# A change to a kernel

A Trainium2 kernel in Tile. Each change is traced through the code before it is run; then its result is given, and at the end why.

## The inputs

From the reference program:

~~~python
D_MODEL = 1024
BATCH = 1
SEQ = 512
DEPTH = 1
RWKV_HEAD_DIM = 64
RWKV_HEADS = D_MODEL // (2 * RWKV_HEAD_DIM)
RWKV_WIDTH = RWKV_HEADS * RWKV_HEAD_DIM
DECAY_LORA = 64
ICLR_LORA = 64
GATE_LORA = 128
GN_EPS = 64e-5
N_DIR = 2
DA_HEAD_DIM = 64
DA_HEADS = D_MODEL // (4 * DA_HEAD_DIM)
DA_V_DIM = 2 * DA_HEAD_DIM
DA_QK_WIDTH = DA_HEADS * 2 * DA_HEAD_DIM
DA_V_WIDTH = DA_HEADS * DA_V_DIM
SUBLN_EPS = 1e-5
Q_BLOCK = 128
ROPE_THETA = 500000.0
ROPE_DIM = DA_HEAD_DIM // 4
D_FF = 4 * D_MODEL
PLE_DIM = 256
N_BRANCH = 2
RMS_EPS = 1e-6
RWKV_COLS = 3 * RWKV_WIDTH + N_DIR * DECAY_LORA + N_DIR * ICLR_LORA + GATE_LORA
DA_COLS = 2 * DA_QK_WIDTH + DA_V_WIDTH
GATE_COLS = N_BRANCH * D_MODEL
IN_COLS = RWKV_COLS + DA_COLS + GATE_COLS
CTX_LEN = 256
GRID_W = 64
RET_HEADS = 4
RET_DK = 128
RET_DV = 128
RET_CHUNK = 128
RET_W = RET_HEADS * RET_DV
RET_SCALE = RET_DK ** -0.5
ATT_HEADS = 8
ATT_KV_HEADS = 2
ATT_GROUP = ATT_HEADS // ATT_KV_HEADS
ATT_HD = 64
EPS = 1e-6
def setup_inputs(seed=0):
    out = dict(first_inputs(seed))
    for name, value in second_inputs(seed + 1).items():
        if name != "x":
            out[name + "_2"] = value
    return out
def setup_inputs(seed=0):
    import zlib
    import numpy as np
    out = dict(_drawn_inputs(seed))
    spreads = {}
    factors = {'rwkv_w2': 8.0,
     'rwkv_a2': 7.043,
     'rwkv_k_k': 4.258,
     'rwkv_k_a': 3.56,
     'rwkv_ln_w': 4.355,
     'rwkv_ln_b': 8.0,
     'da_lk1': 5.232,
     'da_lq2': 5.833,
     'da_lk2': 8.0,
     'da_subln_w': 2.758,
     'norm_ple': 8.0,
     'c_ctx_2': 3.975,
     'norm1_g_2': 8.0,
     'norm2_g_2': 22.745,
     'ret_gn_g_2': 8.0,
     'q_norm_g_2': 8.0,
     'k_norm_g_2': 8.0,
     'final_norm_g_2': 7.596}
    for name, (base, spread) in spreads.items():
        noise = np.random.default_rng([zlib.crc32(name.encode()), seed]).standard_normal(out[name].shape)
        drawn = base * np.exp(spread * noise) if base else spread * noise
        out[name] = jnp.asarray(drawn.astype(out[name].dtype))
    for name, factor in factors.items():
        out[name] = (out[name] * factor).astype(out[name].dtype)
    return out
~~~

## The kernel

This version passes the check below. Parts that the changes do not touch are left out, as marked.

~~~python
import math
from contextlib import ExitStack
import numpy as np
import concourse.bass as bass
import concourse.tile as tile
from concourse import mybir
F32 = mybir.dt.float32
F32R = mybir.dt.float32r
AF = mybir.ActivationFunctionType
ALU = mybir.AluOpType
AX = mybir.AxisListType
P = 128
NT = 512
KT = 8
NC = 256
CH = 64
NCH = NT // CH
# ... lines 18 to 23 stand in the diff
    return np.ascontiguousarray(w.reshape(k // P, P, m // P, P).transpose(2, 1, 0, 3).reshape(m // P, P, k))
def _group(a, g):
    n, p, f = a.shape
    return np.ascontiguousarray(a.reshape(n // g, g, p, f).transpose(0, 2, 1, 3).reshape(n // g, p, g * f))
def _tm(w, g):
    k, m = w.shape
    return np.ascontiguousarray(w.reshape(k // (P * g), g, P, m).transpose(0, 2, 1, 3).reshape(k // (P * g), P, g * m))
def _cols(v):
    return np.ascontiguousarray(np.asarray(v).reshape(-1, P).T)
def _act(x):
    t, d = x.shape
    return np.ascontiguousarray(x.T.reshape(d // P, P, t).transpose(1, 0, 2))
def _half(v):
    return np.ascontiguousarray(np.concatenate([v, v]).reshape(P, 1))
def _params(a):
    rep = lambda v: np.ascontiguousarray(np.broadcast_to(np.asarray(v).reshape(1, -1), (P, np.asarray(v).size)))
    return [
        ("nmix", _cols(a["norm_mix"][0])), ("nffn", _cols(a["norm_ffn"][0])), ("nple", _cols(a["norm_ple"][0])),
        ("nfin", _cols(a["norm_final"])), ("mup", _cols(a["shift_mu_prev"][0])), ("mun", _cols(a["shift_mu_next"][0])),
        ("w0", _cols(a["rwkv_w0"][0].reshape(-1))), ("a0", _cols(a["rwkv_a0"][0].reshape(-1))),
        ("k_k", _cols(a["rwkv_k_k"][0])), ("k_a", _cols(a["rwkv_k_a"][0])), ("r_k", _cols(a["rwkv_r_k"][0].reshape(-1))),
# ... lines 45 to 62 left out
def _consts():
# ... lines 64 to 67 left out
    mask = np.concatenate([(s < t), (s <= t)], 1).astype(f4)
    blk = (np.arange(P)[:, None] // 64 == np.arange(P)[None, :] // 64).astype(f4)
    cen = ident - blk / f4(64)
# ... lines 71 to 80 left out
    das = np.zeros((64, NT), f4)
# ... lines 82 to 92 left out
    rope = np.stack([np.concatenate([dac, dac]), np.concatenate([das, das]), rec, res, atc, ats], 1)
# ... lines 94 to 132 left out
class Kern:
    def __init__(self, nc, tc, io, dbg=None):
        self.nc, self.tc, self.io, self.dbg = nc, tc, io, dbg
        self.lo_turn = 0
    def pool(self, es, name, bufs=1, space=None):
        kw = {} if space is None else {"space": space}
        return es.enter_context(self.tc.tile_pool(name=name, bufs=bufs, reuse_waits="tile", **kw))
    def psum(self, es, name, bufs):
        return es.enter_context(self.tc.tile_pool(name=name, bufs=bufs, space=bass.MemoryType.PSUM, reuse_waits="tile"))
# ... lines 142 to 144 left out
    def setup(self, es):
# ... lines 146 to 151 left out
        self.ident, self.mask = small[:, 0:128], small[:, 128:256]
        self.blk, self.cen, self.scan = small[:, 256:384], small[:, 384:512], small[:, 512:1024]
        self.sel = small[:, 256:384:64]
        ones = self.ones = cp.tile([P, P], F32, name="ones")
        nc.gpsimd.memset(ones, 1.0)
        eps = cp.tile([P, 4], F32, name="eps")
        for i, e in enumerate((1e-6, 64e-5, 1e-5, 0.0)):
            nc.gpsimd.memset(eps[:, i:i + 1], e)
        self.e6, self.egn, self.e5, self.e0 = (eps[:, i:i + 1] for i in range(4))
# ... lines 161 to 175 stand in the diff
        eng.tensor_tensor(out=lo_t[:, :n], in0=raw[:, :n], in1=hi[:, :n].bitcast(F32), op=SUB)
        return hi, lo_t
    def split(self, hi, lo, src, ehi=None, elo=None):
        nc = self.nc
        if ehi is nc.vector:
            nc.vector.tensor_copy(hi, src)
        else:
            nc.scalar.activation(out=hi, in_=src, func=AF.Copy)
        (elo or nc.vector).tensor_tensor(out=lo, in0=src, in1=hi.bitcast(F32), op=SUB)
    def mm3(self, out, terms, start=True, stop=True, **kw):
        mm = self.nc.tensor.matmul
        n = len(terms)
        for i, (ah, al, bh, bl) in enumerate(terms):
            mm(out=out, lhsT=ah, rhs=bh, start=start and i == 0, stop=False, **kw)
            mm(out=out, lhsT=ah, rhs=bl, start=False, stop=False, **kw)
            mm(out=out, lhsT=al, rhs=bh, start=False, stop=stop and i == n - 1, **kw)
    def tok_sums(self, ps, sq, sel, ntok=NT):
        for tt in range(ntok // P):
            self.nc.tensor.matmul(out=ps[:, tt, :], lhsT=sq[:, tt * P:(tt + 1) * P], rhs=sel, start=True, stop=True)
    def tok_bcast(self, ps, r, n, ntok=NT, pool=None):
        nc, q = self.nc, ntok // P
        if n > 1:
            wide = pool.tile([P, q, n, P // n], F32, name="wide", bufs=1)
            nc.scalar.activation(out=wide, in_=r.unsqueeze(3).to_broadcast([P, q, n, P // n]), func=AF.Copy)
        for tt in range(q):
            src = r[:, tt, 0:1].to_broadcast([P, P]) if n == 1 else wide[:, tt].rearrange("p a b -> p (a b)")
            nc.tensor.transpose(ps[:, tt * P:(tt + 1) * P], src, self.ident)
    def rsqrt(self, out, ps, scale, eps):
        self.nc.scalar.activation(out=out, in_=ps, func=AF.Sqrt, bias=eps, scale=scale)
        self.nc.vector.reciprocal(out=out, in_=out)
    def norm_first(self, es, xpool):
        nc = self.nc
        self.xT = xpool.tile([P, KT, NT], F32, name="xT")
        for k in range(0, KT, 2):
            nc.sync.dma_start(out=self.xT[:, k:k + 2], in_=self.io["xT"][:, k:k + 2])
    def gained(self, hi, lo, x, g, k):
# ... lines 212 to 225 stand in the diff
        rB = self.rB = A.tile([P, NT], F32, name="rB")
        r1 = self.r1 = A.tile([P, 4, 1], F32, name="r1")
# ... lines 228 to 240 stand in the diff
                for k in range(KT):
                    x = self.xT[:, k]
                    sq = T2.tile([P, NT], F32, name="t2") if k else acc
                    nc.scalar.activation(out=sq, in_=x, func=AF.Square)
# ... lines 245 to 308 stand in the diff
        self.tok_sums(pst, sq, self.sel)
        rk = R.tile([P, 4, 2], F32, name="rk", bufs=2)
# ... lines 311 to 345 stand in the diff
            pi = t2()
            nc.scalar.activation(out=pi, in_=cum, func=AF.Exp, scale=-1.0)
            pi = chunks(pi)
# ... lines 349 to 359 stand in the diff
            b = t2()
# ... lines 361 to 472 stand in the diff
                    nc.vector.tensor_tensor(out=za, in0=psz, in1=Z, op=ADD)
# ... lines 474 to 486 stand in the diff
        nc.vector.tensor_tensor(out=y, in0=flat(Y[0]), in1=yb, op=ADD)
        sq = t2()
        nc.scalar.activation(out=sq, in_=y, func=AF.Square)
        pst = ps_tp.tile([P, 4, 2], F32, name="tp")
# ... lines 491 to 513 stand in the diff
            nc.sync.dma_start(out=self.io["dbg_yg"][pr], in_=y)
    def swapped(self, T2, z, n):
        zs = T2.tile([P, NT], F32, name="zs", bufs=2)
        for g in range(0, P, 2 * n):
# ... lines 518 to 526 stand in the diff
        return z
    def stack_q(self, pool, q, bufs=2):
        out = []
        for i in range(2):
            own, oth = slice(64 * i, 64 * i + 64), slice(64 - 64 * i, 128 - 64 * i)
            t = pool.tile([P, NT], F32R, name="qs%d" % i, bufs=bufs)
            self.nc.scalar.activation(out=t[own], in_=q[own], func=AF.Copy)
            self.nc.vector.tensor_tensor(out=t[oth], in0=q[own], in1=t[own].bitcast(F32), op=SUB)
            out.append(t)
        return out
    def tm_proj(self, banks, w, ntt, hi, lo, n=512, lo_eng=None):
        io = self.io[w]
        per = io.shape[2] // n
        for c in range(io.shape[0]):
            whi, wlo = self.wload(io[c], lo=lo_eng)
            for j in range(per):
                k = c * per + j
                ws = slice(j * n, (j + 1) * n)
                for tt in range(ntt):
                    ts = slice(tt * P, (tt + 1) * P)
                    self.mm3(banks[tt], [(hi[:, k, ts], lo[:, k, ts], whi[:, ws], wlo[:, ws])],
                             start=k == 0, stop=k == KT - 1)
    def scores(self, ps, qs, i, kd, kl, qt, cols):
        mm = self.nc.tensor.matmul
# ... lines 551 to 554 left out
    def mixer_out(self):
        nc, io = self.nc, self.io
        with ExitStack() as es:
            B = self.pool(es, "B")
# ... lines 559 to 563 left out
            bank = lambda pool, name: pool.tile([P, NT], F32, name=name)
            rope = B.tile([P, 2, NT], F32, name="rope")
            nc.sync.dma_start(out=rope, in_=io["c_rope"][:, 0:2])
            for i in range(2):
                nc.vector.tensor_tensor(out=rope[:, i], in0=rope[:, i], in1=self.rB, op=MUL)
            lam = B.tile([P, 4], F32, name="lam")
            nc.vector.tensor_tensor(out=lam[0:64, 0:2], in0=self.p("lq1", 0, 2)[0:64], in1=self.p("lk1", 0, 2)[0:64], op=MUL)
            pl = ps_tp.tile([P, 2], F32, name="tp")
            nc.tensor.matmul(out=pl, lhsT=self.ones[0:64], rhs=lam[0:64, 0:2], start=True, stop=True)
# ... lines 573 to 577 left out
            vb = [ps_sc.tile([P, 2, NT], F32, name="sc") for _ in range(2)]
            vb = [vb[0][:, 0], vb[0][:, 1], vb[1][:, 0], vb[1][:, 1]]
            self.tm_proj(vb, "w_dav", 4, self.ghi, self.glo)
            for tt in range(4):
                nc.scalar.activation(out=v[:, tt], in_=vb[tt], func=AF.Copy, scale=self.r1[:, tt])
            o = [B.tile([P, NT], F32, name="o%d" % h) for h in range(4)]
            rs4 = B.tile([P, 4, 4], F32, name="rs4")
            pso4 = None
            full = [slice(0, NT)]
# ... lines 587 to 598 stand in the diff
                kl = B.tile([P, NT], F32R, name="kl", bufs=2)
                for i in range(2):
                    own, oth = slice(64 * i, 64 * i + 64), slice(64 - 64 * i, 128 - 64 * i)
                    t = B.tile([P, NT], F32R, name="kd%d" % i, bufs=2)
                    nc.scalar.activation(out=t[own], in_=k[own], func=AF.Copy)
                    nc.scalar.activation(out=t[oth], in_=k[own], func=AF.Copy)
                    nc.vector.tensor_tensor(out=kl[own], in0=k[own], in1=t[own].bitcast(F32), op=SUB)
                    kd.append(t)
                pT = B.tile([P, 4, NT], F32, name="pT", bufs=2)
                for qt in range(4):
                    sc = ps_sc.tile([P, 2, NT], F32, name="sc")
                    for i in range(2):
                        self.scores(sc[:, i], qs[i], i, kd[i], kl, qt, full)
                    st = T2.tile([P, 6], F32, name="st", bufs=3)
                    nc.vector.tensor_reduce(out=st[:, 0:2], in_=sc, axis=AX.X, op=MAX)
                    nc.vector.tensor_scalar(out=st[:, 2:4], in0=st[:, 0:2], scalar1=-0.125, scalar2=None, op0=MUL)
                    pr = [T2.tile([P, NT], F32, name="pr", bufs=4) for _ in range(2)]
                    for i in range(2):
                        nc.scalar.activation(out=pr[i], in_=sc[:, i], func=AF.Exp, scale=0.125, bias=st[:, 2 + i:3 + i],
                                             accum_out=st[:, 4 + i:5 + i])
# ... lines 619 to 622 left out
                    tp = ps_tp.tile([P, 4, P], F32, name="tp")
# ... lines 624 to 632 left out
                pst = ps_tp.tile([P, 4, 1], F32, name="tp")
# ... lines 634 to 638 left out
            for h in range(4):
                psb = bank(ps_tp, "tp")
# ... lines 641 to 644 left out
    def merge(self):
        nc, io = self.nc, self.io
        with ExitStack() as es:
# ... lines 648 to 657 left out
            for m2 in range(4):
                wr = self.wload(io["w_ro"][m2])
                wd = self.wload(io["w_do"][m2], lo=nc.vector)
                for j in range(2):
                    m = 2 * m2 + j
                    acc = []
                    for (whi, wlo), xh, xl, g in ((wr, yhi, ylo, m), (wd, self.dhi, self.dlo, 8 + m)):
                        ps = ps_mm.tile([P, NT], F32, name="mm")
# ... lines 666 to 678 left out
    def residual(self, w, hi, lo, ps_mm, evac, T2, gain):
        for m in range(KT):
            ps = ps_mm.tile([P, NT], F32, name="mm")
            whi, wlo = self.wload(self.io[w][m])
# ... lines 683 to 693 left out
    def rms_bcast(self, ps_tp, r):
        pst = ps_tp.tile([P, 4, 1], F32, name="tp")
        self.tok_sums(pst, self.acc, self.ones[:, 0:1])
        self.rsqrt(r, pst, 1.0 / 1024, self.e6)
        psb = ps_tp.tile([P, NT], F32, name="tp")
        self.tok_bcast(psb, r, 1)
        return psb
    def ffn(self, w1, w2, ps_mm, H, T2, evac, side=None):
        nc, io = self.nc, self.io
        hid = []
        def up(q):
            hh = [H.tile([P, KT, NT], F32R, name=n, bufs=2) for n in ("hhi", "hlo")]
            for j in range(KT):
                ps = ps_mm.tile([P, NT], F32, name="mm")
                whi, wlo = self.wload(io[w1][q * KT + j])
# ... lines 709 to 718 left out
        def down(q):
            hi, lo = hid[q]
            for m in range(KT):
                ps = ps_mm.tile([P, NT], F32, name="mm")
                whi, wlo = self.wload(io[w2][q, m])
# ... lines 724 to 732 left out
    def block1_tail(self, side):
        nc, io, xT = self.nc, self.io, self.xT
        with ExitStack() as es:
# ... lines 736 to 743 left out
            pst = ps_tp.tile([P, 4, 1], F32, name="tp")
# ... lines 745 to 747 left out
            psb = ps_tp.tile([P, NT], F32, name="tp")
# ... lines 749 to 760 left out
        nc, io, xT, r = self.nc, self.io, self.xT, self.r1
# ... lines 762 to 777 left out
                pp = ps_mm.tile([P, NT], F32, name="mm")
# ... lines 779 to 781 left out
                ps = ps_mm.tile([P, NT], F32, name="mm")
# ... lines 783 to 793 left out
    def modulation(self, G):
        nc, io = self.nc, self.io
# ... lines 796 to 802 left out
        def side(es):
            Q = self.pool(es, "Q")
            def work():
                cb = Q.tile([P, 2, 1024], F32, name="cb")
                nc.sync.dma_start(out=cb, in_=io["cvec"].partition_broadcast(P))
                for i in range(2):
                    th = Q.tile([P, 1024], F32, name="wm", bufs=2)
# ... lines 810 to 854 left out
    def context_input(self, Q):
        nc, io = self.nc, self.io
# ... lines 857 to 860 left out
        acc = Q.tile([P, NC], F32, name="cacc")
# ... lines 862 to 869 left out
        pst = self.ps_side.tile([P, 2, 1], F32, name="tp")
# ... lines 871 to 873 left out
        psb = self.ps_side.tile([P, NC], F32, name="tp")
        self.tok_bcast(psb, r, 1, NC)
        rB = Q.tile([P, NC], F32, name="crB")
# ... lines 877 to 890 left out
    def block2(self):
        nc, io, xT = self.nc, self.io, self.xT
        with ExitStack() as es:
            B = self.pool(es, "B2")
# ... lines 895 to 900 left out
            st = B.tile([P, 4, 2], F32, name="st")
            pst = ps_tp.tile([P, 4, 2], F32, name="tp")
# ... lines 903 to 921 left out
            with ExitStack() as e2:
                kv = self.context(B, ps_sc, ps_tp, ps_mm)
                A = self.pool(e2, "A2")
# ... lines 925 to 956 left out
        nc, io = self.nc, self.io
# ... lines 958 to 975 left out
                ps = ps_tp.tile([P, 2, P], F32, name="tp")
# ... lines 977 to 985 left out
                ps = ps_mm.tile([P, NC], F32, name="mm")
# ... lines 987 to 1000 left out
    def attention2(self, A, ckv, ps_mm, ps_sc, ps_tp, mhi, mlo, bank):
        nc, io = self.nc, self.io
        NK = NT + NC
        rope = A.tile([P, 2, NT], F32, name="rope2")
        nc.sync.dma_start(out=rope, in_=io["c_rope"][:, 4:6])
        pst = A.tile([P, 6, 4, 2], F32, name="pst")
# ... lines 1007 to 1020 left out
            p2 = ps_tp.tile([P, n // P, 2], F32, name="tp")
# ... lines 1022 to 1024 left out
        ps = bank(ps_mm, "mm")
# ... lines 1026 to 1028 left out
        for vt, ks in ((vl, slice(0, 4)), (ckv[1], slice(4, 6))):
            n = ks.stop - ks.start
            p2 = ps_tp.tile([P, n, P], F32, name="tp")
# ... lines 1032 to 1035 left out
        kd = [A.tile([P, NK], F32R, name="kd2%d" % i) for i in range(2)]
        kl = [A.tile([P, NK], F32R, name="kl2%d" % i) for i in range(2)]
        for i, cs in ((0, slice(0, NT)), (5, slice(NT, NK))):
# ... lines 1039 to 1041 left out
            psb = ps_tp.tile([P, n], F32, name="tp")
# ... lines 1043 to 1072 left out
                        tp = ps_tp.tile([P, 3, P], F32, name="tp")
# ... lines 1074 to 1082 left out
    def retention2(self, es, ps_mm, ps_sc, ps_tp, mhi, mlo, bank):
        nc, io = self.nc, self.io
        A = T2 = self.pool(es, "R2")
        rope = A.tile([P, 2, NT], F32, name="rope3")
# ... lines 1087 to 1140 left out
            pst = ps_tp.tile([P, 4, 1], F32, name="tp")
# ... lines 1142 to 1174 left out
def kernel(**inputs):
# ... lines 1176 to 1179 left out
    io = {n: nc.dram_tensor(n, v.shape, F32, kind="ExternalInput").ap() for n, v in arrays.items()}
    io["out"] = nc.dram_tensor("out", (P, KT, NT), F32, kind="ExternalOutput").ap()
# ... lines 1182 to 1186 left out
~~~

## The check

Each version is built for the chip and then run in the instruction-level simulator with its race detector on. The run must end, and the outputs must be finite and agree with the reference within bounds. A version can fail by a data race, a semaphore race, a deadlock, NaN or inf, wrong values, a read of memory that it has not written, or a refusal by the build. The simulator fills memory that was never written with NaN and refuses most reads of bytes that still belong to an earlier tile. Tile gives a tile its slot at its first write; tiles of one tag take their slots in the order in which the code first writes them, while other ready work may be reordered; a deadlock over slots is found when the kernel is built. The race detector takes semaphore waits and drains, with what follows from them, as order. Queue order serves between TensorE's matmuls and transposes, except in the row-tile case below; on another engine it does not order a compute instruction's write after an earlier compute instruction's read, whatever the distance. It also counts as data races, when nothing orders them, two engines on one PSUM bank and 32-partition quadrant, reads included; two matmuls from different row tiles of one tiling mode into one bank and quadrant; and two Pool instructions in which different Q7 cores both read or both write the same 16 partitions, the cores being counted from each operand's start partition. A wait on an engine's compute instruction covers its earlier compute instructions. Most reads of SBUF or PSUM bytes last written under another tensor's name are refused, padding included.

## Change 1, to the kernel above

~~~diff
--- before.py
+++ after.py
@@ -18,6 +18,8 @@
 LAMBDA_INIT = 0.8 - 0.6 * math.exp(-0.3 * 0)
 KAPPA = 0.5 * math.exp(-0.5)
 RET_SCALE = 128 ** -0.5
+H0, H1 = slice(0, 64), slice(64, 128)
+RING_A = (3, 3, 3)
 MUL, ADD, SUB, MAX = ALU.mult, ALU.add, ALU.subtract, ALU.max
 def _fm(w):
     k, m = w.shape
@@ -161,15 +163,16 @@
     def p(self, name, i=0, n=1):
         o, w = PRM_O[name]
         return self.prm[:, o + i:o + i + n]
-    def open_ring(self, es, raw, hi, lo):
+    def open_ring(self, es, raw, hi, lo, width=1024):
+        self.wwidth = width
         self.raw = self.pool(es, "raw", raw)
         self.whi = self.pool(es, "whi", hi)
         self.wlo = self.pool(es, "wlo", lo)
     def wload(self, src, n=1024, lo=None):
         nc = self.nc
-        raw = self.raw.tile([P, 1024], F32, name="raw")
-        hi = self.whi.tile([P, 1024], F32R, name="whi")
-        lo_t = self.wlo.tile([P, 1024], F32R, name="wlo")
+        raw = self.raw.tile([P, self.wwidth], F32, name="raw")
+        hi = self.whi.tile([P, self.wwidth], F32R, name="whi")
+        lo_t = self.wlo.tile([P, self.wwidth], F32R, name="wlo")
         nc.sync.dma_start(out=raw[:, :n], in_=src)
         nc.scalar.activation(out=hi[:, :n], in_=raw[:, :n], func=AF.Copy)
         eng = lo or nc.gpsimd
@@ -212,14 +215,19 @@
         self.nc.scalar.activation(out=hi, in_=x, func=AF.Copy, scale=g)
         self.nc.vector.scalar_tensor_tensor(out=lo, in0=x, scalar=g, in1=hi.bitcast(F32), op0=MUL, op1=SUB)
     def proj(self, ps, t, w="w_in"):
-        hi, lo = self.wload(self.io[w][t])
-        self.mm3(ps, [(hi[:, k * P:(k + 1) * P], lo[:, k * P:(k + 1) * P], self.ghi[:, k], self.glo[:, k])
-                      for k in range(KT)])
+        n = self.wwidth
+        for c in range(0, 1024, n):
+            hi, lo = self.wload(self.io[w][t, :, c:c + n], n)
+            k0 = c // P
+            for j in range(n // P):
+                k, js = k0 + j, slice(j * P, (j + 1) * P)
+                self.mm3(ps, [(hi[:, js], lo[:, js], self.ghi[:, k], self.glo[:, k])], start=k == 0, stop=k == KT - 1)
     def phase_a(self, outer, A):
         nc, io = self.nc, self.io
         dram = outer.enter_context(self.tc.tile_pool(name="dram", bufs=1, space=bass.MemoryType.DRAM))
         self.yg = dram.tile([4, P, NT], F32, name="yg")
         self.gates = dram.tile([16, P, NT], F32, name="gates")
+        self.daz = dram.tile([8, P, NT], F32, name="daz")
         self.hc = dram.tile([P, KT, NC], F32, name="hc")
         self.ghi = A.tile([P, KT, NT], F32R, name="ghi")
         self.glo = A.tile([P, KT, NT], F32R, name="glo")
@@ -228,13 +236,12 @@
         acc = self.acc = A.tile([P, NT], F32, name="acc")
         with ExitStack() as es:
             A = self.pool(es, "A1")
-            ps_mm = self.psum(es, "mm", 2)
-            ps_tp = self.psum(es, "tp", 2)
-            ps_ch = self.psum(es, "ch", 2)
-            ps_y = self.psum(es, "y", 1)
-            T2 = self.pool(es, "t2", 5)
-            self.open_ring(es, 2, 2, 2)
-            bank = lambda pool, name, dt=F32: pool.tile([P, NT], dt, name=name)
+            self.ps_mm = self.psum(es, "mm", 2)
+            self.ps_tp = self.psum(es, "tp", 2)
+            self.ps_ch = self.psum(es, "ch", 2)
+            self.ps_y = self.psum(es, "y", 1)
+            T2 = self.T2 = self.pool(es, "t2", 5)
+            self.open_ring(es, *RING_A, 512)
             with ExitStack() as e2:
                 X = self.pool(e2, "X")
                 self.norm_first(e2, X)
@@ -245,64 +252,94 @@
                     if k:
                         nc.gpsimd.tensor_tensor(out=acc, in0=acc, in1=sq, op=ADD)
                     self.gained(self.ghi[:, k], self.glo[:, k], x, self.p("nmix", k), k)
-            pst = ps_tp.tile([P, 4, 1], F32, name="tp")
-            self.tok_sums(pst, acc, self.ones[:, 0:1])
-            self.rsqrt(r1, pst, 1.0 / 1024, self.e6)
-            psb = bank(ps_tp, "tp")
-            self.tok_bcast(psb, r1, 1)
+            psb = self.rms_bcast(self.ps_tp, r1)
             nc.vector.tensor_copy(rB, psb)
-            muc = A.tile([P, 15], F32, name="muc")
+            muc = self.muc = A.tile([P, 15], F32, name="muc")
             nc.vector.tensor_tensor(out=muc, in0=self.p("mup", 0, 15), in1=self.p("mun", 0, 15), op=ADD)
             nc.vector.tensor_scalar(out=muc, in0=muc, scalar1=-1.0, scalar2=1.0, op0=MUL, op1=ADD)
-            half = A.tile([P, 24], F32, name="half")
+            half = self.half = A.tile([P, 24], F32, name="half")
             nc.vector.tensor_scalar(out=half[:, 0:16], in0=self.p("w0", 0, 16), scalar1=0.5, scalar2=None, op0=MUL)
             nc.vector.tensor_scalar(out=half[:, 16:20], in0=self.p("k_a", 0, 4), scalar1=0.5, scalar2=None, op0=MUL)
             nc.vector.tensor_scalar(out=half[:, 20:24], in0=self.p("k_a", 0, 4), scalar1=-0.5, scalar2=1.0, op0=MUL, op1=ADD)
-            lora = A.tile([P, 3, 512], F32, name="lora")
+            lora = self.lora = A.tile([P, 3, 512], F32, name="lora")
             for i, n in enumerate(("w_w2", "w_a2", "w_g2")):
                 nc.scalar.dma_start(out=lora[:, i], in_=io[n])
-            def shifted(t, out):
-                ps = bank(ps_mm, "mm")
-                self.proj(ps, t)
-                u = T2.tile([P, NT + 2], F32, name="u", bufs=2)
-                nc.gpsimd.memset(u[:, 0:NT + 2:NT + 1], 0.0)
-                nc.vector.tensor_tensor(out=u[:, 1:NT + 1], in0=ps, in1=rB, op=MUL)
-                a = T2.tile([P, NT], F32, name="t2")
-                nc.scalar.activation(out=a, in_=u[:, 1:NT + 1], func=AF.Copy, scale=muc[:, t:t + 1])
-                nc.vector.scalar_tensor_tensor(out=a, in0=u[:, 0:NT], scalar=self.p("mup", t), in1=a, op0=MUL, op1=ADD)
-                nc.vector.scalar_tensor_tensor(out=out, in0=u[:, 2:NT + 2], scalar=self.p("mun", t), in1=a, op0=MUL, op1=ADD)
-            th = A.tile([P, NT], F32, name="th")
-            ad = A.tile([P, NT], F32, name="ad")
-            sg = A.tile([P, NT], F32, name="sg")
-            shifted(12, th)
+            th = self.th = A.tile([P, NT], F32, name="th")
+            ad = self.ad = A.tile([P, NT], F32, name="ad")
+            sg = self.sg = A.tile([P, NT], F32, name="sg")
+            self.shifted(12, th)
             nc.scalar.activation(out=th, in_=th, func=AF.Tanh)
-            shifted(13, ad)
-            R = self.pool(es, "R")
+            self.shifted(13, ad)
+            self.R = self.pool(es, "R")
+            gates = iter([("g", t) for t in range(16)])
+            das = iter([("d", t) for t in range(8)])
+            st = [dict() for _ in range(4)]
+            for _ in self.prep(0, st[0]):
+                pass
             for pr in range(4):
-                self.rwkv_pair(pr, es, A, R, T2, ps_mm, ps_tp, ps_ch, ps_y, shifted, th, ad, sg, lora, half, bank)
-            for t in range(16):
-                ps = bank(ps_mm, "mm")
-                self.proj(ps, 27 + t)
-                z = T2.tile([P, NT], F32, name="gz", bufs=2)
-                nc.vector.tensor_tensor(out=z, in0=ps, in1=rB, op=MUL)
-                nc.scalar.activation(out=z, in_=z, func=AF.Tanh, scale=0.5)
-                nc.sync.dma_start(out=self.gates[t], in_=z)
-    def rwkv_pair(self, pr, es, A, R, T2, ps_mm, ps_tp, ps_ch, ps_y, shifted, th, ad, sg, lora, half, bank):
-        nc = self.nc
-        t2 = lambda name="t2": T2.tile([P, NT], F32, name=name)
+                nxt = self.prep(pr + 1, st[pr + 1]) if pr < 3 else iter(())
+                self.weave(self.solve(pr, st[pr]), nxt, das, 2, 3)
+                self.weave(self.chain(pr, st[pr]), nxt, gates, 4, 2)
+                for _ in nxt:
+                    pass
+                self.finish(pr, st[pr])
+            for it in (das, gates):
+                for j in it:
+                    self.filler(j)
+    def weave(self, main, nxt, jobs, njobs, every):
+        n = 0
+        for i, _ in enumerate(main):
+            next(nxt, None)
+            if i % every == every - 1 and n < njobs:
+                self.filler(next(jobs, None))
+                n += 1
+        while n < njobs:
+            self.filler(next(jobs, None))
+            n += 1
+    def filler(self, job):
+        if job is None:
+            return
+        nc, T2 = self.nc, self.T2
+        kind, t = job
+        ps = self.ps_mm.tile([P, NT], F32, name="mm")
+        z = T2.tile([P, NT], F32, name="gz", bufs=1)
+        if kind == "g":
+            self.proj(ps, 27 + t)
+            nc.vector.tensor_tensor(out=z, in0=ps, in1=self.rB, op=MUL)
+            nc.scalar.activation(out=z, in_=z, func=AF.Tanh, scale=0.5)
+            nc.sync.dma_start(out=self.gates[t], in_=z)
+        else:
+            self.proj(ps, 15 + t)
+            nc.scalar.activation(out=z, in_=ps, func=AF.Copy)
+            nc.sync.dma_start(out=self.daz[t], in_=z)
+    def shifted(self, t, out):
+        nc, T2 = self.nc, self.T2
+        ps = self.ps_mm.tile([P, NT], F32, name="mm")
+        self.proj(ps, t)
+        u = T2.tile([P, NT + 2], F32, name="u", bufs=1)
+        nc.gpsimd.memset(u[:, 0:NT + 2:NT + 1], 0.0)
+        nc.vector.tensor_tensor(out=u[:, 1:NT + 1], in0=ps, in1=self.rB, op=MUL)
+        a = T2.tile([P, NT], F32, name="t2")
+        nc.scalar.activation(out=a, in_=u[:, 1:NT + 1], func=AF.Copy, scale=self.muc[:, t:t + 1])
+        nc.vector.scalar_tensor_tensor(out=a, in0=u[:, 0:NT], scalar=self.p("mup", t), in1=a, op0=MUL, op1=ADD)
+        nc.vector.scalar_tensor_tensor(out=out, in0=u[:, 2:NT + 2], scalar=self.p("mun", t), in1=a, op0=MUL, op1=ADD)
+    def shifted_gate(self):
+        nc, sg = self.nc, self.sg
+        self.shifted(14, sg)
+        nc.scalar.activation(out=sg, in_=sg, func=AF.Tanh, scale=0.5)
+        nc.vector.tensor_scalar(out=sg, in0=sg, scalar1=0.5, scalar2=0.5, op0=MUL, op1=ADD)
+    def t2(self):
+        return self.T2.tile([P, NT], F32, name="t2")
+    def prep(self, pr, o):
+        nc, R, T2, lora, half = self.nc, self.R, self.T2, self.lora, self.half
+        ps_tp, ps_mm, t2 = self.ps_tp, self.ps_mm, self.t2
         chunks = lambda ap: ap.rearrange("p (c t) -> p c t", t=CH)
-        half0, half1 = slice(0, 64), slice(64, 128)
-        kt = R.tile([P, NT], F32, name="kt", bufs=1)
-        rt = R.tile([P, NT], F32, name="rt", bufs=2)
-        vt = R.tile([P, NT], F32, name="vt", bufs=2)
-        kk = R.tile([P, NT], F32, name="kk", bufs=1)
-        shifted(4 + pr, kt)
-        shifted(0 + pr, rt)
-        shifted(8 + pr, vt)
-        if pr == 0:
-            shifted(14, sg)
-            nc.scalar.activation(out=sg, in_=sg, func=AF.Tanh, scale=0.5)
-            nc.vector.tensor_scalar(out=sg, in0=sg, scalar1=0.5, scalar2=0.5, op0=MUL, op1=ADD)
+        kt = R.tile([P, NT], F32, name="kt")
+        rt = R.tile([P, NT], F32, name="rt")
+        vt = R.tile([P, NT], F32, name="vt")
+        kk = R.tile([P, NT], F32, name="kk")
+        self.shifted(4 + pr, kt)
+        yield
         sq = t2()
         nc.scalar.activation(out=sq, in_=kt, func=AF.Square, scale=self.p("k_k", pr))
         pst = ps_tp.tile([P, 4, 2], F32, name="tp")
@@ -311,35 +348,31 @@
         nc.scalar.activation(out=rk, in_=pst, func=AF.Sqrt, bias=self.e0)
         nc.vector.tensor_scalar(out=rk, in0=rk, scalar1=1e-12, scalar2=None, op0=MAX)
         nc.vector.reciprocal(out=rk, in_=rk)
-        psb = bank(ps_tp, "tp")
+        self.shifted(0 + pr, rt)
+        yield
+        psb = ps_tp.tile([P, NT], F32, name="tp")
         self.tok_bcast(psb, rk, 2, pool=T2)
         nc.vector.scalar_tensor_tensor(out=kk, in0=kt, scalar=self.p("k_k", pr), in1=psb, op0=MUL, op1=MUL)
-        W = [R.tile([P, 2, 4, 2, CH], F32, name="W", bufs=3) for _ in range(2)]
-        QR, G, BT, PC, kd = [], [], [], [], []
+        self.shifted(8 + pr, vt)
+        yield
+        W = o["W"] = [R.tile([P, 2, 4, 2, CH], F32, name="W", bufs=3) for _ in range(2)]
+        QR, GQ, GR, BT, PC, kd = [o.setdefault(n, []) for n in ("QR", "GQ", "GR", "BT", "PC", "kd")]
         for d in range(2):
             rev = (lambda ap: ap[:, ::-1]) if d else (lambda ap: ap)
-            if d:
-                vd = T2.tile([P, NT], F32, name="vrev", bufs=1)
-                nc.vector.tensor_copy(vd, rev(vt))
-            else:
-                vd = vt
-            psv = ps_tp.tile([P, NCH, CH], F32, name="tp")
-            for c in range(NCH):
-                cs = slice(c * CH, (c + 1) * CH)
-                nc.tensor.matmul(out=psv[half1, c], lhsT=vd[half0, cs], rhs=self.cen[half0, half0], start=True, stop=True)
-                nc.tensor.matmul(out=psv[half0, c], lhsT=vd[half1, cs], rhs=self.cen[half1, half1], start=True, stop=True)
-            for j in range(2):
-                nc.scalar.activation(out=W[j][half1, d, :, 0], in_=psv[half1, 4 * j:4 * j + 4], func=AF.Copy)
-                nc.scalar.activation(out=W[j][half0, d, :, 1], in_=psv[half0, 4 * j:4 * j + 4], func=AF.Copy)
             ds_ = slice(d * 64, d * 64 + 64)
             ms = slice(pr * P, (pr + 1) * P)
-            psw = bank(ps_mm, "mm")
-            nc.tensor.matmul(out=psw, lhsT=lora[ds_, 0, ms], rhs=rev(th[ds_]), start=True, stop=True)
+            psw = ps_mm.tile([P, NT], F32, name="mm")
+            nc.tensor.matmul(out=psw, lhsT=lora[ds_, 0, ms], rhs=rev(self.th[ds_]), start=True, stop=True)
             lw = t2()
             nc.scalar.activation(out=lw, in_=psw, func=AF.Tanh, scale=0.5, bias=half[:, 4 * d + pr:4 * d + pr + 1])
             nc.vector.tensor_scalar(out=lw, in0=lw, scalar1=-KAPPA, scalar2=-KAPPA, op0=MUL, op1=ADD)
             cum = t2()
             nc.vector.tensor_tensor_scan(out=cum, data0=self.scan, data1=lw, initial=0.0, op0=MUL, op1=ADD)
+            psa = ps_mm.tile([P, NT], F32, name="mm")
+            nc.tensor.matmul(out=psa, lhsT=lora[ds_, 1, ms], rhs=rev(self.ad[ds_]), start=True, stop=True)
+            ta = t2()
+            nc.scalar.activation(out=ta, in_=psa, func=AF.Tanh, scale=0.5, bias=half[:, 8 + 4 * d + pr:9 + 4 * d + pr])
+            yield
             pb = T2.tile([P, NCH, CH + 1], F32, name="pb", bufs=1)
             nc.gpsimd.memset(pb[:, :, 0], 1.0)
             nc.scalar.activation(out=pb[:, :, 1:], in_=chunks(cum), func=AF.Exp)
@@ -349,11 +382,7 @@
             pc = R.tile([P, NCH], F32, name="pc", bufs=4)
             nc.gpsimd.tensor_copy(pc, pb[:, :, CH])
             PC.append(pc)
-            psa = bank(ps_mm, "mm")
-            nc.tensor.matmul(out=psa, lhsT=lora[ds_, 1, ms], rhs=rev(ad[ds_]), start=True, stop=True)
-            ta = t2()
-            nc.scalar.activation(out=ta, in_=psa, func=AF.Tanh, scale=0.5, bias=half[:, 8 + 4 * d + pr:9 + 4 * d + pr])
-            qr = R.tile([P, NCH, P], F32, name="QR", bufs=3)
+            qr = R.tile([P, NCH, P], F32, name="QR", bufs=4)
             nc.gpsimd.tensor_tensor(out=qr[:, :, 0:CH], in0=chunks(rev(kk)), in1=pb[:, :, 0:CH], op=MUL)
             nc.gpsimd.tensor_tensor(out=qr[:, :, CH:], in0=chunks(rev(rt)), in1=pb[:, :, 1:], op=MUL)
             QR.append(qr)
@@ -361,112 +390,149 @@
             nc.vector.scalar_tensor_tensor(out=b, in0=ta, scalar=1.0, in1=rev(kk), op0=ADD, op1=MUL)
             nc.vector.tensor_scalar(out=ta, in0=ta, scalar1=half[:, 16 + pr:17 + pr], scalar2=half[:, 20 + pr:21 + pr],
                                     op0=MUL, op1=ADD)
-            kd_ = R.tile([P, NT], F32, name="kd", bufs=2)
+            kd_ = R.tile([P, NT], F32, name="kd%d" % d)
             nc.gpsimd.tensor_tensor(out=kd_, in0=ta, in1=rev(kt), op=MUL)
             kd.append(kd_)
-            bk = R.tile([P, NCH, P], F32, name="BK", bufs=2)
-            for h, (bc, kc) in ((half0, (0, CH)), (half1, (CH, 0))):
-                nc.vector.scalar_tensor_tensor(out=bk[h, :, bc:bc + CH], in0=chunks(b)[h], scalar=0.5, in1=pi[h],
-                                               op0=MUL, op1=MUL)
+            bk = R.tile([P, NCH, P], F32, name="BK")
+            for h, (bc, kc) in ((H0, (0, CH)), (H1, (CH, 0))):
+                nc.vector.scalar_tensor_tensor(out=bk[h, :, bc:bc + CH], in0=chunks(b)[h], scalar=0.5, in1=pi[h], op0=MUL, op1=MUL)
                 nc.vector.tensor_tensor(out=bk[h, :, kc:kc + CH], in0=chunks(kd_)[h], in1=pi[h], op=MUL)
-            g = R.tile([P, NCH, 2, P], F32, name="G", bufs=3)
-            bt = [R.tile([P, 4, P], F32, name="BT", bufs=4) for _ in range(2)]
+            yield
+            gq = R.tile([P, NCH, 2, CH], F32, name="GQ", bufs=2)
+            gr = R.tile([P, NCH, 2, CH], F32, name="GR", bufs=4)
+            GQ.append(gq)
+            GR.append(gr)
             for c in range(0, NCH, 4):
                 psg = [ps_tp.tile([P, 4, P], F32, name="tp") for _ in range(2)]
                 for j in range(4):
-                    for par, h in enumerate((half0, half1)):
+                    for par, h in enumerate((H0, H1)):
                         nc.tensor.matmul(out=psg[par][:, j], lhsT=bk[h, c + j], rhs=qr[h, c + j], start=True, stop=True)
                 for par in range(2):
-                    nc.vector.tensor_tensor(out=g[:, c:c + 4, par], in0=psg[par],
-                                            in1=self.mask.unsqueeze(1).to_broadcast([P, 4, P]), op=MUL)
+                    for g, cs in ((gq, slice(0, CH)), (gr, slice(CH, P))):
+                        nc.vector.tensor_tensor(out=g[:, c:c + 4, par], in0=psg[par][:, :, cs],
+                                                in1=self.mask[:, cs].unsqueeze(1).to_broadcast([P, 4, CH]), op=MUL)
+                yield
+            bt = R.tile([P, NCH, P], F32, name="BT", bufs=4)
             for c in range(0, NCH, 4):
                 pst = ps_tp.tile([P, 4, P], F32, name="tp")
                 for j in range(4):
                     nc.tensor.transpose(pst[:, j], bk[:, c + j], self.ident)
-                nc.scalar.activation(out=bt[c // 4], in_=pst, func=AF.Copy)
-            G.append(g)
+                nc.scalar.activation(out=bt[:, c:c + 4], in_=pst, func=AF.Copy)
             BT.append(bt)
-        dg = R.tile([P, 32, 32], F32, name="S4", bufs=3)
+            yield
+            if d:
+                vd = T2.tile([P, NT], F32, name="vrev", bufs=1)
+                nc.vector.tensor_copy(vd, rev(vt))
+            else:
+                vd = vt
+            psv = ps_tp.tile([P, NCH, CH], F32, name="tp")
+            for c in range(NCH):
+                cs = slice(c * CH, (c + 1) * CH)
+                nc.tensor.matmul(out=psv[H1, c], lhsT=vd[H0, cs], rhs=self.cen[H0, H0], start=True, stop=True)
+                nc.tensor.matmul(out=psv[H0, c], lhsT=vd[H1, cs], rhs=self.cen[H1, H1], start=True, stop=True)
+            for j in range(2):
+                nc.scalar.activation(out=W[j][H1, d, :, 0], in_=psv[H1, 4 * j:4 * j + 4], func=AF.Copy)
+                nc.scalar.activation(out=W[j][H0, d, :, 1], in_=psv[H0, 4 * j:4 * j + 4], func=AF.Copy)
+            yield
+        b0, b1 = kd
+        nc.gpsimd.tensor_tensor(out=b0, in0=b0, in1=rt, op=MUL)
+        nc.gpsimd.tensor_tensor(out=b1, in0=b1, in1=rt[:, ::-1], op=MUL)
+        bs = t2()
+        nc.gpsimd.tensor_tensor(out=bs, in0=b0, in1=b1[:, ::-1], op=ADD)
+        br = R.tile([P, P], F32, name="br")
+        nc.vector.tensor_scalar(out=br, in0=self.blk, scalar1=self.p("r_k", pr), scalar2=None, op0=MUL)
+        psb = ps_mm.tile([P, NT], F32, name="mm")
+        nc.tensor.matmul(out=psb, lhsT=br, rhs=bs, start=True, stop=True)
+        bv = o["bv"] = R.tile([P, NT], F32, name="bv", bufs=2)
+        nc.vector.tensor_tensor(out=bv, in0=psb, in1=vt, op=MUL)
+        yield
+    def solve(self, pr, o):
+        nc, R, ps_tp, t2 = self.nc, self.R, self.ps_tp, self.t2
+        GQ = o["GQ"]
+        s4 = lambda: R.tile([P, 32, 32], F32, name="S4", bufs=3)
+        dg = s4()
         nc.gpsimd.memset(dg[:, 16:], 0.0)
         for d in range(2):
             for par in range(2):
                 for bl in range(2):
                     qs = slice(par * 64 + bl * 32, par * 64 + bl * 32 + 32)
-                    nc.scalar.activation(out=dg[qs, d * 8:d * 8 + 8], in_=G[d][qs, :, par, bl * 32:bl * 32 + 32], func=AF.Copy)
-        L = R.tile([P, 32, 32], F32, name="S4", bufs=3)
+                    nc.scalar.activation(out=dg[qs, d * 8:d * 8 + 8], in_=GQ[d][qs, :, par, bl * 32:bl * 32 + 32], func=AF.Copy)
+        L = s4()
         nc.vector.transpose(out=L, in_=dg.rearrange("p u t -> p t u"))
-        T = R.tile([P, 32, 32], F32, name="S4", bufs=3)
+        T = s4()
         nc.gpsimd.memset(T, 0.0)
         nc.gpsimd.memset(T.rearrange("p a b -> p (a b)")[:, 0:1024:33], 1.0)
+        mv = o["mv"] = []
+        rows = (H0, H1)
+        for j in range(2):
+            psm = ps_tp.tile([P, 4, 2, CH], F32, name="tp")
+            for i in range(4):
+                for d in range(2):
+                    for par in range(2):
+                        r, q = rows[par], rows[1 - par]
+                        nc.tensor.matmul(out=psm[r, i, d], lhsT=GQ[d][q, 4 * j + i, par], rhs=o["W"][j][q, d, i, par],
+                                         start=True, stop=True)
+            mv.append(R.tile([P, 4, 2, CH], F32, name="mv", bufs=2))
+            nc.scalar.activation(out=mv[j], in_=psm, func=AF.Copy)
         for j in range(31):
             n, m = 31 - j, j + 1
-            tmp = R.tile([P, 1024], F32, name="S4", bufs=3)
+            tmp = s4().rearrange("p a b -> p (a b)")
             tv = tmp[:, :n * m].rearrange("p (a b) -> p a b", b=m)
             nc.vector.tensor_tensor(out=tv, in0=L[:, j + 1:, j:j + 1].to_broadcast([P, n, m]),
                                     in1=T[:, j:j + 1, 0:m].to_broadcast([P, n, m]), op=MUL)
             nc.vector.tensor_tensor(out=T[:, j + 1:, 0:m], in0=T[:, j + 1:, 0:m], in1=tv, op=SUB)
-        tn = R.tile([P, 32, 32], F32, name="S4", bufs=3)
+            if j % 4 == 3:
+                yield
+        tn, td = s4(), s4()
         nc.vector.transpose(out=tn.rearrange("p u i -> p i u"), in_=T.rearrange("p t i -> p i t"))
-        td = R.tile([P, 32, 32], F32, name="S4", bufs=3)
         nc.vector.transpose(out=td.rearrange("p u t -> p t u"), in_=T)
-        TT = R.tile([P, 16, CH], F32, name="TT", bufs=1)
+        TT = o["TT"] = R.tile([P, 16, CH], F32, name="TT", bufs=2)
         ys = t2().rearrange("p (u i) -> p u i", i=32)
         psy = ps_tp.tile([P, 16, 32], F32, name="tp")
-        for par in range(2):
-            q0, q1 = slice(par * 64, par * 64 + 32), slice(par * 64 + 32, par * 64 + 64)
+        quads = [(slice(q, q + 32), slice(q + 32, q + 64), q // 64) for q in (0, 64)]
+        for q0, q1, par in quads:
             nc.gpsimd.memset(TT[q1, :, 0:32], 0.0)
             nc.scalar.activation(out=TT[q0, :, 0:32], in_=td[q0, 0:16], func=AF.Copy)
             nc.scalar.activation(out=TT[q1, :, 32:], in_=td[q1, 0:16], func=AF.Copy)
             for u in range(16):
-                nc.tensor.matmul(out=psy[q1, u], lhsT=G[u // 8][q0, u % 8, par, 32:64], rhs=tn[q0, u], start=True, stop=True,
+                nc.tensor.matmul(out=psy[q1, u], lhsT=GQ[u // 8][q0, u % 8, par, 32:64], rhs=tn[q0, u], start=True, stop=True,
                                  tile_position=(q0.start, q1.start))
             nc.scalar.activation(out=ys[q1], in_=psy[q1], func=AF.Copy, scale=-1.0)
+        yield
         psx = ps_tp.tile([P, 16, 32], F32, name="tp")
-        for par in range(2):
-            q0, q1 = slice(par * 64, par * 64 + 32), slice(par * 64 + 32, par * 64 + 64)
+        for q0, q1, par in quads:
             for u in range(16):
                 nc.tensor.matmul(out=psx[q0, u], lhsT=ys[q1, u], rhs=td[q1, u], start=True, stop=True,
                                  tile_position=(q1.start, q0.start))
             nc.vector.tensor_copy(TT[q0, :, 32:], psx[q0])
-        Y = [ps_y.tile([P, NCH, CH], F32, name=f"y{d}") for d in range(2)]
-        rows = (half0, half1)
-        mv = []
-        for j in range(2):
-            psm = ps_tp.tile([P, 4, 2, CH], F32, name="tp")
-            for i in range(4 * j, 4 * j + 4):
-                for d in range(2):
-                    for par in range(2):
-                        r, o = rows[par], rows[1 - par]
-                        nc.tensor.matmul(out=psm[r, i % 4, d], lhsT=G[d][o, i, par, 0:CH], rhs=W[j][o, d, i % 4, par],
-                                         start=True, stop=True)
-            mv.append(R.tile([P, 4, 2, CH], F32, name="mv", bufs=2))
-            nc.scalar.activation(out=mv[j], in_=psm, func=AF.Copy)
+        yield
+    def chain(self, pr, o):
+        nc, R, ps_ch = self.nc, self.R, self.ps_ch
+        QR, GR, BT, PC, W, TT, mv = (o[n] for n in ("QR", "GR", "BT", "PC", "W", "TT", "mv"))
+        Y = o["Y"] = [self.ps_y.tile([P, NCH, CH], F32, name="y%d" % d) for d in range(2)]
+        rows = (H0, H1)
+        both = [(d, par, rows[par]) for d in range(2) for par in range(2)]
         Z = None
         for i in range(NCH):
+            w = W[i // 4][:, :, i % 4]
             if i:
                 pse = ps_ch.tile([P, 2, CH], F32, name="ch")
-                for d in range(2):
-                    for par in range(2):
-                        r = rows[par]
-                        nc.tensor.matmul(out=pse[r, d], lhsT=QR[d][r, i, 0:CH], rhs=Z[r, d], start=True, stop=True)
+                for d, par, r in both:
+                    nc.tensor.matmul(out=pse[r, d], lhsT=QR[d][r, i, 0:CH], rhs=Z[r, d], start=True, stop=True)
                 e = R.tile([P, 2, CH], F32, name="e", bufs=2)
                 nc.vector.tensor_tensor(out=e, in0=pse, in1=mv[i // 4][:, i % 4], op=ADD)
             else:
                 e = mv[0][:, 0]
             pss = ps_ch.tile([P, 2, CH], F32, name="ch")
-            for d in range(2):
-                for par in range(2):
-                    r = rows[par]
-                    nc.tensor.matmul(out=pss[r, d], lhsT=TT[r, d * 8 + i], rhs=e[r, d], start=True, stop=True)
-            nc.vector.tensor_scalar(out=W[i // 4][half0, :, i % 4, 0], in0=pss[half0], scalar1=-1.0, scalar2=None, op0=MUL)
-            nc.scalar.activation(out=W[i // 4][half1, :, i % 4, 1], in_=pss[half1], func=AF.Copy, scale=-1.0)
+            for d, par, r in both:
+                nc.tensor.matmul(out=pss[r, d], lhsT=TT[r, d * 8 + i], rhs=e[r, d], start=True, stop=True)
+            nc.vector.tensor_scalar(out=w[H0, :, 0], in0=pss[H0], scalar1=-1.0, scalar2=None, op0=MUL)
+            nc.scalar.activation(out=w[H1, :, 1], in_=pss[H1], func=AF.Copy, scale=-1.0)
             zn = None
             if i < NCH - 1:
                 psz = ps_ch.tile([P, 2, CH], F32, name="ch")
-                for d in range(2):
-                    for par in range(2):
-                        r = rows[par]
-                        nc.tensor.matmul(out=psz[r, d], lhsT=BT[d][i // 4][:, i % 4, r], rhs=W[i // 4][:, d, i % 4, par], start=True, stop=True)
+                for d, par, r in both:
+                    nc.tensor.matmul(out=psz[r, d], lhsT=BT[d][:, i, r], rhs=w[:, d, par], start=True, stop=True)
                 zn = R.tile([P, 2, CH], F32, name="z", bufs=3)
                 if i:
                     za = R.tile([P, 2, CH], F32, name="za", bufs=2)
@@ -474,13 +540,15 @@
                 for d in range(2):
                     nc.vector.tensor_scalar(out=zn[:, d], in0=(za if i else psz)[:, d], scalar1=PC[d][:, i:i + 1],
                                             scalar2=None, op0=MUL)
-            for d in range(2):
-                for par in range(2):
-                    r = rows[par]
-                    if i:
-                        nc.tensor.matmul(out=Y[d][r, i], lhsT=Z[r, d], rhs=QR[d][r, i, CH:], start=True, stop=False)
-                    nc.tensor.matmul(out=Y[d][r, i], lhsT=W[i // 4][:, d, i % 4, par], rhs=G[d][:, i, par, CH:], start=i == 0, stop=True)
+            for d, par, r in both:
+                if i:
+                    nc.tensor.matmul(out=Y[d][r, i], lhsT=Z[r, d], rhs=QR[d][r, i, CH:], start=True, stop=False)
+                nc.tensor.matmul(out=Y[d][r, i], lhsT=w[:, d, par], rhs=GR[d][:, i, par], start=i == 0, stop=True)
             Z = zn
+            yield
+    def finish(self, pr, o):
+        nc, R, T2, t2, ps_tp, ps_mm = self.nc, self.R, self.T2, self.t2, self.ps_tp, self.ps_mm
+        Y = o["Y"]
         yb, y = t2(), t2()
         flat = lambda ap: ap.rearrange("p c t -> p (c t)")
         nc.scalar.activation(out=yb, in_=flat(Y[1])[:, ::-1], func=AF.Copy)
@@ -491,23 +559,14 @@
         self.tok_sums(pst, sq, self.sel)
         rn = R.tile([P, 4, 2], F32, name="rk", bufs=2)
         self.rsqrt(rn, pst, 1.0 / 64, self.egn)
-        psb = bank(ps_tp, "tp")
+        psb = ps_tp.tile([P, NT], F32, name="tp")
         self.tok_bcast(psb, rn, 2, pool=T2)
         nc.vector.scalar_tensor_tensor(out=y, in0=y, scalar=self.p("ln_w", pr), in1=psb, op0=MUL, op1=MUL)
-        b0, b1 = kd
-        nc.gpsimd.tensor_tensor(out=b0, in0=b0, in1=rt, op=MUL)
-        nc.gpsimd.tensor_tensor(out=b1, in0=b1, in1=rt[:, ::-1], op=MUL)
-        bs = t2()
-        nc.gpsimd.tensor_tensor(out=bs, in0=b0, in1=b1[:, ::-1], op=ADD)
-        br = R.tile([P, P], F32, name="br", bufs=2)
-        nc.vector.tensor_scalar(out=br, in0=self.blk, scalar1=self.p("r_k", pr), scalar2=None, op0=MUL)
-        psb = bank(ps_mm, "mm")
-        nc.tensor.matmul(out=psb, lhsT=br, rhs=bs, start=True, stop=True)
-        t = t2()
-        nc.vector.tensor_tensor(out=t, in0=psb, in1=vt, op=MUL)
-        nc.vector.scalar_tensor_tensor(out=y, in0=y, scalar=self.p("ln_b", pr), in1=t, op0=ADD, op1=ADD)
-        psg = bank(ps_mm, "mm")
-        nc.tensor.matmul(out=psg, lhsT=lora[:, 2, pr * P:(pr + 1) * P], rhs=sg, start=True, stop=True)
+        nc.vector.scalar_tensor_tensor(out=y, in0=y, scalar=self.p("ln_b", pr), in1=o["bv"], op0=ADD, op1=ADD)
+        if pr == 0:
+            self.shifted_gate()
+        psg = ps_mm.tile([P, NT], F32, name="mm")
+        nc.tensor.matmul(out=psg, lhsT=self.lora[:, 2, pr * P:(pr + 1) * P], rhs=self.sg, start=True, stop=True)
         nc.vector.tensor_tensor(out=y, in0=y, in1=psg, op=MUL)
         nc.sync.dma_start(out=self.yg[pr], in_=y)
         if self.dbg and "yg" in self.dbg:
@@ -518,9 +577,9 @@
             self.nc.sync.dma_start(out=zs[g:g + n], in_=z[g + n:g + 2 * n])
             self.nc.sync.dma_start(out=zs[g + n:g + 2 * n], in_=z[g:g + n])
         return zs
-    def rotated(self, T2, z, n, c, s):
+    def rotated(self, T2, z, n, c, s, src=None):
         nc = self.nc
-        zs = self.swapped(T2, z, n)
+        zs = self.swapped(T2, z if src is None else src, n)
         nc.gpsimd.tensor_tensor(out=z, in0=z, in1=c, op=MUL)
         nc.vector.tensor_tensor(out=zs, in0=zs, in1=s, op=MUL)
         nc.vector.tensor_tensor(out=z, in0=z, in1=zs, op=ADD)
@@ -587,12 +646,10 @@
             sqs = []
             for h in range(4):
                 zs = []
-                for t in (15 + h, 19 + h):
-                    ps = bank(ps_mm, "mm")
-                    self.proj(ps, t)
+                for t in (h, 4 + h):
                     z = T2.tile([P, NT], F32, name="z", bufs=3)
-                    nc.scalar.activation(out=z, in_=ps, func=AF.Copy)
-                    zs.append(self.rotated(T2, z, 32, rope[:, 0], rope[:, 1]))
+                    nc.sync.dma_start(out=z, in_=self.daz[t])
+                    zs.append(self.rotated(T2, z, 32, rope[:, 0], rope[:, 1], self.daz[t]))
                 q, k = zs
                 qs = self.stack_q(B, q)
                 kd = []
~~~

### Trace

1. The hunks in order, without judgement.
- Lines 18, 161: constants `H0`, `H1`, `RING_A`. The weight ring gets a `width`; phase A uses 512, three buffers each of `raw`, `whi` and `wlo`.
- Line 212: `proj` loads a 1024-wide row in `wwidth` pieces. A DRAM tile `daz` [8,P,NT] is added.
- Line 228: pools become attributes, with PSUM `mm` 2, `tp` 2, `ch` 2, `y` 1. `u` and `gz` drop to `bufs=1`.
- Line 245: `rwkv_pair` splits into the generators `prep`, `solve`, `chain` and the function `finish`, interleaved by `weave`, with projections as `filler`.
- Lines 311 to 361: `G` is split into `GQ` (`bufs=2`) and `GR` (`bufs=4`). `QR` goes to 4, `BT` becomes one [P,NCH,P] tile of 4 bufs, and `W` stays at 3.
- Lines 361 to 513: solve, chain and finish bodies. `bv` is made early and `sg` is made in `finish(0)`.
- Lines 518, 587: `rotated` takes a `src`; `mixer_out` reads `daz` instead of projecting.

2. `proj` at width 512: `c` is 0 then 512, `k0` 0 then 4, `j` 0..3, so `k` covers 0..7. The start flag holds only at `k == 0` and the stop flag at `k == KT - 1`. `io[w][t, :, c:c + n]` is [P,512], and the columns `js` are those of block `k`. Is the bank cleared twice? Only the first matmul of `k=0` has start, so it is not. Other callers of `open_ring` get `width=1024` and one trip.

3. PSUM space: `mm` 2 + `tp` 2 + `ch` 2 + `y0` 1 + `y1` 1 = 8 banks, exactly the eight that exist. Thus `tp` has two slots in all.

4. SBUF per partition in bytes.
- R: kt, rt, vt, kk 8192; rk 64; W 12288; pc 128; QR 16384; kd0, kd1 4096; BK 4096; GQ 8192; GR 16384; BT 16384; br 512; bv 4096; S4 12288; mv 4096; TT 8192; e, z, za 3584. Total 118976.
- T2: t2 10240, u 2056, gz, wide and vrev 6144, pb 2080. Total 20520.
- Rings: 9 x 2048 = 18432.
- A1: 12444.
- Outer: ghi, glo 32768, rB 2048, acc 2048, r1 16. Total 36880.
- The sum is 207252. `small` 4096 (its columns reach at least 1024), `ones` 512 and `eps` 16 bring it to 211876, against about 212,800 usable (about 208 KiB). X is closed before R opens. About 950 bytes remain for `prm`, whose width stands in lines left out, and for padding. The total cannot be closed from the printed lines, so a refusal for space stays a residual risk.

5. Weave counts. `prep` yields after: (1) kt, (2) rt, (3) vt; for d=0 (4) ta, (5) BK, (6) psg c=0, (7) psg c=4, (8) BT, (9) W; for d=1 (10) to (15) the same; (16) bv. `solve` yields at j = 3, 7, 11, 15, 19, 23, 27 (seven), then after `psy` and after `psx`: nine. `chain` yields eight, so prep's sixteen segments fit. Fillers are 2 per pair from `das` (8) and 4 from `gates` (16), so both lists are used up.

6. W has three buffers and two tiles per pair. Segment 9 of `prep(1)` writes both W tiles of pair 1 ahead of `chain(0)` in the code. The first takes the third slot; the second waits until W[0] of pair 0 is read for the last time at chain i=3. Does that block chain? `chain` uses the tags `ch`, `e`, `z`, `za`, `y0`, `y1`, and none is first written by `prep`. Ready chain work can go ahead while one `tp` slot (`psv`) stays held. This one closes.

7. GQ has two buffers, and `prep(0)` fills both (d=0, d=1). Their readers are all in `solve(0)`: the `dg` copies, the `psm` matmuls and, last, `nc.tensor.matmul(out=psy[q1, u], lhsT=GQ[u // 8][q0, u % 8, par, 32:64], ...)`. GQ[0] of pair 0 is therefore free only after the `psy` matmuls of u=0..7 for both parities.

8. When does pair 1 ask for a GQ slot? At the sixth solve yield (j=23), `weave` resumes `prep(1)` into segment 6: `gq = R.tile(..., name="GQ", bufs=2)`, then c=0: `psg = [ps_tp.tile([P, 4, P], F32, name="tp") for _ in range(2)]`, filled by matmuls from `bk` and `qr`. Each psg is 4 x 128 x 4 = 2048 bytes, one bank. BK has its single slot back and QR has four slots, so these matmuls can run and take both `tp` slots.

9. The psg tiles are emptied by `nc.vector.tensor_tensor(out=g[:, c:c + 4, par], ...)`, with `gq` first in the loop. Its first write needs a GQ slot, and both belong to pair 0. So psg[0] and psg[1] stay live until GQ[0] of pair 0 is released. The `gr` writes do not release psg while the `gq` reads remain.

10. Can `psy` run then? `psy = ps_tp.tile([P, 16, 32], F32, name="tp")` has the same tag and is first written after j=30. That comes later in the code than the two psg of segment 6 (j=23) and the two of segment 7 (j=27). Tiles of one tag are first written in code order, so `psy` cannot overtake psg. It waits for a `tp` slot behind them.

11. The ring is: pair 1's `gq` write waits for the release of GQ[0] of pair 0; that waits for the `psy` matmuls; those wait for a `tp` slot; both slots wait for psg to be read by the `gq` write. Is there another exit? `psm`, the `tp` user of `solve(0)` that also reads GQ, comes before the first yield and frees nothing here. Reordering of other ready work helps no link. The cycle holds on every schedule, already at pr=0.

12. Remaining places, briefly. `TT` has two slots, and `mv` has two slots read by chain(0) before solve(1). `sg` is made in `finish(0)` before its first read by `psg`. `daz[t]` is written by filler for all t before `mixer_out` reads it, with q at `h` and k at `4 + h`, matching tiles 15+h and 19+h. None adds an earlier fault.

13. Weighing: the GQ/`tp` cycle is certain from the printed lines and is met when the build schedules `prep(1)` inside `solve(0)`. The space total is tight but unproven. The forecast is a slot deadlock found at build.

Verdict before the run: it deadlocks (chance of passing: 5 in 100).

### Result

The version deadlocked.

~~~text
DeadlockException: Deadlock detected!
Tile TT_3315 (needed by I-3318, InstMemset from kernel.py::494) is waiting for a slot of tag 'TT' (without tag= or offset=, a tile's tag is its name) of pool 'R' (bufs=2); all of that tag's slots are held by TT_1083, TT_2222.
Tile br_2771 (needed by I-2772, InstTensorScalarPtr from kernel.py::443) is waiting for a slot of tag 'br' (without tag= or offset=, a tile's tag is its name) of pool 'R' (bufs=1); all of that tag's slots are held by br_1632.
Tile u_1880 (needed by I-1881, InstMemset from kernel.py::320) is waiting for a slot of tag 'u' (without tag= or offset=, a tile's tag is its name) of pool 't2' (bufs=1); all of that tag's slots are held by u_1761.
Tile pb_2095 (needed by I-2096, InstMemset from kernel.py::377) is waiting for a slot of tag 'pb' (without tag= or offset=, a tile's tag is its name) of pool 't2' (bufs=1); all of that tag's slots are held by pb_1259.
Tile whi_1435 (needed by I-1438, InstActivation from kernel.py::177) is waiting for a slot of tag 'whi' (without tag= or offset=, a tile's tag is its name) of pool 'whi' (bufs=3); all of that tag's slots are held by whi_1282, whi_1300, whi_1417.
Tile GQ_988 (needed by I-1000, InstTensorTensor from kernel.py::412) is waiting for a slot of tag 'GQ' (without tag= or offset=, a tile's tag is its name) of pool 'R' (bufs=2); all of that tag's slots are held by GQ_464, GQ_559.
Tile tp_1056 (needed by I-1058, InstMatmult from kernel.py::409) is waiting for a slot of tag 'tp' (without tag= or offset=, a tile's tag is its name) of pool 'tp' (bufs=2); all of that tag's slots are held by tp_990, tp_991.
Tile mm_1279 (needed by I-1287, InstMatmult from kernel.py::192) is waiting for a slot of tag 'mm' (without tag= or offset=, a tile's tag is its name) of pool 'mm' (bufs=2); all of that tag's slots are held by mm_1216, mm_1223.
[cut]
~~~

## Trying a fix

Steps 8 to 11 found it: GQ_988 waits for GQ_464 and GQ_559, while tp_1056 waits for tp_990 and tp_991, the psg tiles. The list is cut. A repair must emit psy before prep's sixth segment; a third GQ buffer needs 4096 bytes, which step 4 does not find.

~~~diff
--- before.py
+++ after.py
@@ -482,5 +482,5 @@
                                     in1=T[:, j:j + 1, 0:m].to_broadcast([P, n, m]), op=MUL)
             nc.vector.tensor_tensor(out=T[:, j + 1:, 0:m], in0=T[:, j + 1:, 0:m], in1=tv, op=SUB)
-            if j % 4 == 3:
+            if j % 6 == 5:
                 yield
         tn, td = s4(), s4()
~~~

The loop now yields at j=5, 11, 17, 23 and 29, so prep stops after BK and its GQ writes follow psy. solve yields seven times and chain eight; prep's sixteenth segment falls to the drain loop already there, and both das fillers still fit. W's second tile still waits for chain i=3, which needs no tp slot. The space total and parts hidden behind the deadlock, such as the daz reads, remain the risk; passing is likelier than not. Chance of passing: 72 in 100.

The patched version passed the check.

The run confirms that the patch cures the fault: with `psy` written ahead of the sixth segment, the build and the simulator run end well; no chip ran it. It gives up some overlap: seven `prep` segments instead of nine fall inside `solve`. "A repair must emit psy" is too strong: a third `GQ` buffer would break the ring too, if smaller rings freed its 4096 bytes. A cap on `prep` in `weave`, at five segments inside `solve`, would be another way.

## Why change 1 failed

A tile's slot comes back only after its last use, and tiles of one tag are first written in code order; the second rule stands in the check's text. So a `psg` whose `gq` write waits for pair 0 must not stand before pair 0's `psy` when both `tp` slots can be taken. Before the change nothing of the next pair stood inside a solve in the code, and `G` had three slots.

On a chip. The build stops while the instructions are being ordered, so no program exists and nothing reaches a chip.

The trace in hindsight. The forecast was right, and steps 7 to 11 decided it. The recount agrees: sixteen prep segments, nine solve yields, eight chain yields, and 207252 then 211876 bytes. Step 4 left the space open because the width of `prm` stands in lines left out; the patched version keeps every pool and tile size and passes, so the space fits. Step 6's wait on W holds in the patched version as well: the ninth segment is resumed at the second chain yield, after i=1, so its second W tile still waits for i=3, and the run passed. Step 2's remark on other callers of `open_ring` rests on left-out lines.

To carry over. When a generator for the next iteration is woven into the current one, check at each resume point whether its tiles can take all slots of a shared tag while their evacuation needs a slot that the current iteration frees only through a later tile of that same tag.
